# A change to a kernel

A Trainium2 kernel in raw Bass. Each change is traced through the code before it is run; then its result is given, and at the end why.

## The inputs

From the reference program:

~~~python
D_MODEL = 1024
BATCH = 1
SEQ = 1024
DEPTH = 1
N_MEM = 256
HEAD_DIM = 64
MIX_WIDTH = D_MODEL
NSA_HEADS = (MIX_WIDTH // 2) // HEAD_DIM
NSA_KV_GROUPS = 2
NSA_HPG = NSA_HEADS // NSA_KV_GROUPS
NSA_WIDTH = NSA_HEADS * HEAD_DIM
NSA_KV_WIDTH = NSA_KV_GROUPS * HEAD_DIM
CMP_BLOCK = 32
CMP_STRIDE = 16
CMP_HIDDEN = 2 * HEAD_DIM
SEL_BLOCK = 64
SEL_TOPK = 8
WINDOW = 512
Q_BLOCK = 128
RET_HEADS = (MIX_WIDTH - NSA_WIDTH) // HEAD_DIM
RET_WIDTH = RET_HEADS * HEAD_DIM
RET_CHUNK = 128
ROPE_BASE = 10000.0
PROJ_WIDTH = NSA_WIDTH + 6 * NSA_KV_WIDTH + 3 * NSA_HEADS + 4 * RET_WIDTH
PROJ_SPLIT_POINTS = (NSA_WIDTH, NSA_WIDTH + 6 * NSA_KV_WIDTH,
                     NSA_WIDTH + 6 * NSA_KV_WIDTH + 3 * NSA_HEADS)
MEM_HEADS = 4
MEM_WIDTH = MEM_HEADS * HEAD_DIM
N_GROUPS = 4
EXPERTS_PER_GROUP = 8
N_EXPERTS = N_GROUPS * EXPERTS_PER_GROUP
TOP_K_IN_GROUP = 2
EXPERT_FF = D_MODEL // 4
MOE_BLOCK = 128
EPS = 1e-6
NEG_INF = -1e30
FORCE_SCORE = 1e9
~~~

The reference program's inputs, by name, type and shape:

~~~text
x: float32 [1, 1024, 1024]
mem: float32 [1, 256, 1024]
mix_norm: float32 [1, 1024]
w_in: float32 [1, 1024, 3352]
nsa_q_norm: float32 [1, 64]
nsa_kcmp_norm: float32 [1, 64]
nsa_ksel_norm: float32 [1, 64]
nsa_kwin_norm: float32 [1, 64]
cmp_pos_k: float32 [1, 32, 64]
cmp_pos_v: float32 [1, 32, 64]
cmp_k_w1: float32 [1, 2048, 128]
cmp_k_w2: float32 [1, 128, 64]
cmp_v_w1: float32 [1, 2048, 128]
cmp_v_w2: float32 [1, 128, 64]
nsa_out_norm: float32 [1, 512]
ret_out_norm: float32 [1, 512]
w_out: float32 [1, 1024, 1024]
mem_x_norm: float32 [1, 1024]
mem_kv_norm: float32 [1, 1024]
mem_wq: float32 [1, 1024, 256]
mem_wkv: float32 [1, 1024, 512]
mem_q_norm: float32 [1, 64]
mem_k_norm: float32 [1, 64]
mem_wo: float32 [1, 256, 1024]
ffn_norm: float32 [1, 1024]
router_group_w: float32 [1, 1024, 4]
router_group_b: float32 [1, 4]
router_expert_w: float32 [1, 4, 1024, 8]
router_expert_b: float32 [1, 4, 8]
exp_w_gate: float32 [1, 32, 1024, 256]
exp_w_up: float32 [1, 32, 1024, 256]
exp_w_down: float32 [1, 32, 256, 1024]
~~~

## The kernel

This version passes the check below. Parts that the changes do not touch are left out, as marked.

~~~python
from contextlib import ExitStack
import numpy as np
import concourse.bass as bass
from concourse import mybir
F32 = mybir.dt.float32
F32R = mybir.dt.float32r
BF16 = mybir.dt.bfloat16
I32 = mybir.dt.int32
ALU = mybir.AluOpType
ACT = mybir.ActivationFunctionType
AX = mybir.AxisListType
P = 128
D = 1024
S = 1024
KT = D // P
NT = S // P
HD = 64
# ... lines 18 to 21 left out
NMEM = 256
# ... lines 23 to 28 left out
NE = 32
EG = 8
FF = 256
MAXI = 48
SLOTS = 4
RING = 6
ROWS_RING = 5
AHEAD = 5
STEPS = 3
ROUNDS = NE // SLOTS - 1
BASE = 4 + STEPS * ROUNDS
TURNS_MAX = ROUNDS + MAXI - BASE
NONE = 1 << 20
# ... lines 42 to 49 left out
    at, places = 0, {}
# ... lines 51 to 58 left out
                    ("place", 1), ("tile", 16), ("item", 48), ("thr4", 4)])
class Chain:
    def __init__(self, eng, sem, base=0):
        self.eng, self.sem, self.base, self.n = eng, sem, base, 0
# ... lines 63 to 74 left out
def bc(ap, shape):
    return ap.to_broadcast(shape)
# ... lines 77 to 81 left out
def phase_project(nc, m, io):
    with ExitStack() as st:
        sem = phase_semaphores(nc, m)
        sb = lambda n, s, d=F32: st.enter_context(nc.sbuf_tensor(n, s, d))
        ps = lambda n: st.enter_context(nc.psum_tensor(n, [P, 512], F32))
# ... lines 87 to 111 left out
        yp, sp_ = ps("yp"), ps("stp")
# ... lines 113 to 119 left out
        w, home, at = {}, {}, 0
# ... lines 121 to 130 left out
        with nc.Block() as block:
# ... lines 132 to 177 left out
            def _(act):
# ... lines 179 to 194 left out
                def keep_q(i):
# ... lines 196 to 202 left out
                    for g in range(NG):
                        for odd in range(2):
                            r, to = slice(HD * g, HD * g + HD), slice(HD * odd, HD * odd + HD)
# ... lines 206 to 250 left out
            def _(pool):
# ... lines 252 to 260 left out
                def split(i):
                    pool.wait_ge(s["evac"], 5 * i + 5)
                    for b, t in enumerate((m.ksT, m.kwT)):
                        nc.gpsimd.tensor_copy(t[:, :, bass.ts(i, P)], kt[:, b]).then_inc(s["split"], 1)
                        pool.wait_ge(s["split"], 4 * i + 2 * b + 1)
                        nc.gpsimd.tensor_tensor(t[HD:P, :, bass.ts(i, P)], kt[HD:P, b], t[HD:P, :, bass.ts(i, P)],
                                                ALU.subtract).then_inc(s["split"], 1)
                        pool.wait_ge(s["split"], 4 * i + 2 * b + 2)
# ... lines 269 to 380 left out
            def _(pe):
                def turn(bank, pieces):
                    for k, p in enumerate(pieces):
                        last = nc.tensor.transpose(tp[bank][:, k * P:(k + 1) * P], p, m.c("ident"))
                    last.then_inc(s["turned"], 1)
# ... lines 386 to 474 left out
        for half in range(2):
# ... lines 476 to 487 left out
def phase_attend(nc, m, io):
    T = 2
    units = list(attention_units())
    before = list(m.taken)
    m.taken.clear()
    with ExitStack() as st:
        sem = phase_semaphores(nc, m)
        sb = lambda n, s, d=F32: st.enter_context(nc.sbuf_tensor(n, s, d))
        at_ = lambda a, n: m.arena[:, a:a + n]
# ... lines 497 to 515 left out
        hT = sb("memT", [P, KT, NMEM])
# ... lines 517 to 564 left out
        def place(j, k, n):
            if j % 2 == 0:
                return pT_sel[:, k:k + n]
            return pT_win[:, k:k + n] if k < 4 else pT_last[:, 0:n]
# ... lines 569 to 587 left out
        with nc.Block() as block:
# ... lines 589 to 638 left out
            def _(pe):
                def scores(u):
# ... lines 641 to 654 left out
                    for first, last_, at in score_parts(n):
                        put = lambda a, b: dst[:, at + a - first:at + b - first]
# ... lines 657 to 670 left out
                def turn(u):
                    pe.wait_ge(s["expd"], u + 1)
                    for j, (k, n) in enumerate(pieces[u]):
                        f = first_piece[u] + j
                        if f >= 2:
                            pe.wait_ge((s["evac0"], s["evac1"])[f % 2], f // 2)
                        for b in range(n):
                            last = nc.tensor.transpose(tp[f % 2][:, b * P:(b + 1) * P],
                                                       probs[u % 2][:, (k + b) * P:(k + b + 1) * P], m.c("ident"))
                        last.then_inc(s["turned"], 1)
# ... lines 681 to 697 left out
                def back(j):
# ... lines 699 to 846 left out
            def evacuate(eng, copy, u, parity, sem_):
                h, at = units[u][2], u // NH
                for j, (k, n) in enumerate(pieces[u]):
                    f = first_piece[u] + j
                    if f % 2 == parity:
                        eng.wait_ge(s["turned"], f + 1)
# ... lines 853 to 859 left out
            def _(act):
                def softmax(u):
                    p, i, h, branch, _, n = units[u]
                    act.wait_ge(s["nmax"], u + 1)
                    if u >= 2:
                        act.wait_ge(s["turned"], first_piece[u - 1])
                    if u % PER == 0 and p >= 2:
                        act.wait_ge(s["weighed"], p - 1)
# ... lines 868 to 871 left out
                def take(j):
# ... lines 873 to 875 left out
                    nc.scalar.activation(oT[:], ov[j % 2][:], ACT.Copy).then_inc(s["taken"], 1)
# ... lines 877 to 893 left out
                def compressed_keys():
                    act.wait_ge(c["turned"], 1)
                    act.wait_ge(c["cleared"], 1)
                    for half in range(2):
                        r = slice(HD * half, HD * half + HD)
                        nc.scalar.activation(m.kcT[r, :, half, 0:NCR],
                                             K0[r, 256:256 + 2 * NCR].rearrange("p (g c) -> p g c", g=NG),
                                             ACT.Copy, scale=m.gcol[r, 5:6]).then_inc(c["kcT"], 1)
# ... lines 902 to 911 left out
                nc.scalar.activation(qhi[0][:], qT[:].rearrange("p a b q -> p (a b) q"),
                                     ACT.Copy).then_inc(s["qsplit"], 1)
                for u in range(SLOTS_USED):
                    n = chosen_at(u, 12)
                    if n is not None:
                        act.wait_ge(c["nturned"], n + 1)
                        act.wait_ge(c["cleared"], 1)
                        nc.scalar.activation(m.notselT[0:NSEL, chosen[n] - m.first_sel],
                                             K0[0:NSEL, 0:NG * P].rearrange("p (g q) -> p g q", g=NG),
                                             ACT.Copy).then_inc(c["nevac"], 1)
# ... lines 922 to 943 left out
                    if k is not None:
# ... lines 945 to 950 left out
                        nc.scalar.activation(cpT[k % 2], K1.rearrange("p (k q) -> p k q", k=4),
                                             ACT.Copy).then_inc(c["pevac"], 1)
                    k = choice_at(u, 8)
                    if k is not None:
                        act.wait_ge(c["outed"], k + 1)
                        nc.scalar.activation(gcmp[CHOICE[k]], K1, ACT.Copy).then_inc(c["kept"], 1)
            @block.gpsimd
            def _(pool):
                def split(p):
                    pool.wait_ge(s["q_in"], 64 * (p + 1))
                    pool.wait_ge(s["qsplit"], 2 * p)
                    if p >= 2:
                        pool.wait_ge(s["scored"], PER * (p - 1))
                    q = qT[:].rearrange("p a b q -> p (a b) q")
                    nc.gpsimd.tensor_copy(qhi[p % 2][:], q).then_inc(s["qsplit"], 1)
                    pool.wait_ge(s["qsplit"], 2 * p + 1)
                    nc.gpsimd.tensor_tensor(qlo[p % 2][:], q, qhi[p % 2][:], ALU.subtract).then_inc(s["qsplit"], 1)
# ... lines 968 to 971 left out
                for u in range(SLOTS_USED):
                    if u == 0:
# ... lines 974 to 976 left out
                        nc.gpsimd.memset(m.kcT[:], 0.0).then_inc(c["cleared"], 1)
# ... lines 978 to 1003 left out
                    if k is not None:
                        i = CHOICE[k]
                        pool.wait_ge(c["kept"], k + 1)
                        g3 = m.gate[:, i * 24:(i + 1) * 24].rearrange("p (h c) -> p c h", c=3)
                        nc.gpsimd.tensor_tensor(heads(gcmp[i]), heads(gcmp[i]), bc(g3[:, 0, :].unsqueeze(2), [P, NH, HD]),
                                                ALU.mult).then_inc(c["gated"], 1)
# ... lines 1010 to 1013 left out
            def _(dve):
                done = Chain(dve, s["chain"])
                def maximum(u):
                    n = units[u][5]
                    dve.wait_ge(s["scored"], u + 1)
                    nc.vector.tensor_reduce(nmax[:, u % 4:u % 4 + 1], score_view(u),
                                            AX.XY if n == 5 else AX.X, ALU.max, negate=True).then_inc(s["nmax"], 1)
                def weigh(j):
# ... lines 1022 to 1024 left out
                    if branch == 0:
                        dve.wait_ge(s["expd"], PER * (p + 1))
                        done(nc.vector.reciprocal(w[b][:], den[b][:]))
                        nc.vector.tensor_tensor(w[b][:].rearrange("p (c h) -> p c h", c=2),
                                                w[b][:].rearrange("p (c h) -> p c h", c=2), g3[:, 1:3, :],
                                                ALU.mult).then_inc(s["weighed"], 1)
                        dve.wait_ge(s["weighed"], p + 1)
# ... lines 1032 to 1037 left out
                def finish(p, step):
# ... lines 1039 to 1041 left out
                    elif step == 2:
                        dve.wait_ge(c["gated"], turn_of[TILES[p]] + 1)
# ... lines 1044 to 1082 left out
                def compressed():
# ... lines 1084 to 1090 left out
                    dve.wait_ge(c["cleared"], 1)
# ... lines 1092 to 1188 left out
def phase_mix(nc, m, io, out):
# ... lines 1190 to 1192 left out
        for X, t in step:
            use[X, t] = f
            f += TURNS[X]
    before = list(m.taken)
    m.taken.clear()
    with ExitStack() as st:
        sem = phase_semaphores(nc, m)
        sb = lambda n, s, d=F32: st.enter_context(nc.sbuf_tensor(n, s, d))
# ... lines 1201 to 1204 left out
        ps = lambda n, w=512: st.enter_context(nc.psum_tensor(n, [P, w], F32))
# ... lines 1206 to 1222 left out
        s = {n: sem("x_" + n) for n in (
# ... lines 1224 to 1226 left out
        o_in = [sem("x_o0"), sem("x_o1")]
# ... lines 1228 to 1233 left out
        with nc.Block() as block:
            @block.sync
            def _(sp):
                def load(t):
                    if t >= 2:
                        sp.wait_ge(s["turned"], use["A", t - 2] + 2)
# ... lines 1240 to 1252 left out
                for step in range(1, len(steps)):
# ... lines 1254 to 1260 left out
                    if 0 <= t < NT:
                        sp.wait_ge(s["x2"], 2 * t + 2)
                        sp.wait_ge(s["rsE"], t + 1)
                        sp.wait_ge(s["cleared"], 2)
                        sp.dma_start(rv[t], row(t)).then_inc(s["kept"], 16)
                        sp.dma_start(av[t], x1(t)).then_inc(s["kept"], 16)
# ... lines 1267 to 1271 left out
                sp.wait_ge(s["kept"], 32 * NT)
                sp.wait_ge(s["late_in"], 32)
            @block.tensor
            def _(pe):
                def turn(X, t):
                    f = use[X, t]
                    src = dict(A=lambda k: o[t % 2][:, k * P:(k + 1) * P], B=lambda k: h1[t % 2][:, k * P:(k + 1) * P],
                               C=lambda k: qn[:, k * P:(k + 1) * P],
                               D=lambda k: pr[:].rearrange("p h c -> p (h c)")[:, k * P:(k + 1) * P],
                               E=lambda k: om[:, k * P:(k + 1) * P], F=lambda k: h3[:, k * P:(k + 1) * P])[X]
                    if X == "A":
                        pe.wait_ge(*loaded(t))
                    else:
                        ready, n = dict(B=(s["h1"], 1), C=(s["qn"], 1), D=(s["expd"], MH), E=(s["om"], 1), F=(s["h3"], 1))[X]
                        pe.wait_ge(ready, n * (t + 1))
                    for j in range(TURNS[X]):
                        if f + j >= 2:
                            pe.wait_ge(s["evac"], f + j - 1)
                        for k in range(4 if TURNS[X] == 2 else 2):
                            last = nc.tensor.transpose(tp[(f + j) % 2][:, k * P:(k + 1) * P], src(4 * j + k),
                                                       m.c("ident"))
                        last.then_inc(s["turned"], 1)
# ... lines 1294 to 1350 left out
            def _(act):
                counts = dict(A=(s["mmA"], 2), B=(s["mmB"], 1), C=(s["mmC"], 1), D=(s["mmD"], 1), E=(s["mmE"], 2), F=(s["mmF"], 1))
                def evac(X, t):
# ... lines 1354 to 1357 left out
                    for j in range(TURNS[X]):
                        act.wait_ge(s["turned"], f + j + 1)
# ... lines 1360 to 1363 left out
                def work(X, t):
# ... lines 1365 to 1370 left out
                    elif X == "B":
                        act.wait_ge(s["mmB"], t + 1)
                        nc.scalar.activation(qraw[:], qb[:, 0:256], ACT.Copy).then_inc(s["qraw"], 1)
# ... lines 1374 to 1403 left out
            def _(pool):
                nc.gpsimd.memset(others[:, :, D + 1:ROW], 0.0).then_inc(s["cleared"], 1)
                nc.gpsimd.memset(m.row0[:, D + 1:ROW], 0.0).then_inc(s["cleared"], 1)
# ... lines 1407 to 1416 left out
            def _(dve):
                done = Chain(dve, s["chain"])
                def residual(t, mm, mark):
                    for half in range(2):
                        c = slice(512 * half, 512 * half + 512)
                        dve.wait_ge(mm, 2 * t + half + 1)
                        nc.vector.tensor_tensor(x1(t)[:, c], x1(t)[:, c], pj[half][:], ALU.add).then_inc(mark, 1)
                        dve.wait_ge(mark, 2 * t + half + 1)
# ... lines 1425 to 1441 left out
                def work(X, t):
# ... lines 1443 to 1445 left out
                    elif X == "H":
# ... lines 1447 to 1450 left out
                        if t >= 2:
                            dve.wait_ge(s["turned"], use["B", t - 2] + 2)
                        nc.vector.scalar_tensor_tensor(h1[t % 2], x1(t), rsA[:], gx[:], ALU.mult,
                                                       ALU.mult).then_inc(s["h1"], 1)
                    elif X == "B":
# ... lines 1456 to 1460 left out
                        if t:
                            dve.wait_ge(s["turned"], use["C", t - 1] + 1)
# ... lines 1463 to 1470 left out
                    elif X == "D":
                        dve.wait_ge(s["mmD"], t + 1)
                        if t:
                            dve.wait_ge(s["turned"], use["E", t - 1] + 1)
# ... lines 1475 to 1478 left out
                    elif X == "G":
# ... lines 1480 to 1483 left out
                        if t:
                            dve.wait_ge(s["turned"], use["F", t - 1] + 2)
# ... lines 1486 to 1515 left out
def spread(t):
    n = MAXI - BASE
    return t[:, BASE:BASE + STEPS * n].rearrange("p (o j) -> p o j", j=STEPS)[:, :, 1]
def phase_experts(nc, m, io, out):
    with ExitStack() as st:
# ... lines 1521 to 1529 stand in the diff
        hot = m.spare[:, NE * NE:NE * NE + 2 * NT * NE].rearrange("p (k t e) -> p k t e", k=2, t=NT)
        prod = m.spare[:, NE * NE + 2 * NT * NE:].rearrange("p (k t e) -> p k t e", k=2, t=NT)
        diag, less, named = [m.spare[0:NE, k * NE:(k + 1) * NE] for k in range(3)]
# ... lines 1533 to 1538 left out
        at, row = [free[:, k:k + 2 * NT].rearrange("p (k t) -> p k t", k=2) for k in (32, 48)]
        item = m.item
        lead = free[:, 0:4 * NT].rearrange("p (t g) -> p t g", g=4)
        rhot, hits = m.rhot, m.hits
        tok, small = [free[:, k:k + MAXI] for k in (2 * P, 2 * P + MAXI)]
        PART = NT // 2
        flat = lambda t: t.rearrange("p k t -> p (k t)")
# ... lines 1546 to 1565 stand in the diff
        wm = ps("ewm")
# ... lines 1567 to 1576 stand in the diff
        FIXED = 4 + STEPS * AHEAD
        FIRST = 4 + SLOTS * AHEAD
        def nth(b, j):
            return j if b is None else STEPS * b + FIXED + j
        def turn(b, j, size):
            n = j if b is None else FIXED + j
            return n // size + 1 if b is None else b + n // size + 1
        def place(b, j, size):
# ... lines 1585 to 1592 stand in the diff
            return turn(b, j, STEPS)
        def after(b, j):
            if b is None:
                return (None, j + 1) if j < FIXED - 1 else (0, 0)
            return (b, j + 1) if j < STEPS - 1 else (b + 1, 0)
# ... lines 1598 to 1621 left out
        with nc.Block() as block:
            @block.sync
            def _(sp):
                def expert(at):
                    return sp.value_load(m.experts[0:1, at], min_val=0, max_val=NE - 1)
                def load(wait, n, experts, part):
# ... lines 1628 to 1651 left out
                with sp.Fori(0, last) as b:
# ... lines 1653 to 1657 left out
                    load("down", nth(b, 1) + 1, looped(b + 1, 1), load_down)
                load("down", nth(last, 0), looped(last, 2), load_down)
            @block.gpsimd
            def _(pool):
                def row_of(b, j):
                    return m.rows[:, bass.ds(nth(b, j), 1)]
                def gather(b, j, freed=None):
# ... lines 1665 to 1671 stand in the diff
                    nc.gpsimd.tensor_copy(idx[k][:], row_of(b, j)).then_inc(s["idx"], 1)
                    pool.wait_ge(s["idx"], n + 1)
# ... lines 1674 to 1718 stand in the diff
                for j in range(4, ROWS_RING):
                    gather(None, j)
                for n in range(FIXED):
                    ahead = n + ROWS_RING
                    if ahead < FIXED + STEPS:
# ... lines 1724 to 1753 stand in the diff
                    pool.wait_ge(kept[j], 16 * (last + used(0, j)))
                for k in range(ROWS_RING):
                    if k not in [place(0, j, ROWS_RING) for j in range(STEPS)]:
                        pool.wait_ge(got[k], 16 * len(range(k, FIXED, ROWS_RING)))
            @block.tensor
            def _(pe):
                def turn_x(b, j):
                    k = place(b, j, ROWS_RING)
                    pe.wait_ge(got[k], 16 * turn(b, j, ROWS_RING))
                    for half in range(2):
# ... lines 1764 to 1767 left out
                        last.then_inc(s["turned"], 1)
                def gates(b, j):
                    n = nth(b, j)
                    pe.wait_ge(s["xT0"], 4 * n + 4)
                    pe.wait_ge(s["xT1"], n + 1)
# ... lines 1773 to 1778 left out
                    last.then_inc(s["gated"], 1)
                def down(b, j, n):
                    pe.wait_ge(s["hT"], n + 1)
# ... lines 1782 to 1785 left out
                    for half in range(2):
                        for c in range(2):
                            for slot, _, r in lanes(b, j):
                                last = nc.tensor.matmul(yp[half][r, :], hT[:, c, r],
                                                        down_w[slot][:, c, 512 * half:512 * half + 512],
                                                        start=c == 0, stop=c == 1)
                    last.then_inc(s["down"], 1)
                def turn_h(b, j):
                    pe.wait_ge(s["h"], nth(b, j) + 1)
                    for c in range(2):
# ... lines 1796 to 1804 stand in the diff
                def map_rows():
                    pe.wait_ge(rs["ihot"], 2)
                    for n in range(2 * NT):
                        pe.wait_ge(rs["rhot"], n // PART + 1)
                        last = nc.tensor.matmul(rm[:, 0:2 * MAXI], rhot[:, n, :], ihot[:, n].rearrange("p a i -> p (a i)"),
# ... lines 1810 to 1826 left out
                rows = both[:].rearrange("p t e -> p (t e)")
                nc.tensor.matmul(tot[:, 0:256], m.c("ones"), rows, start=True, stop=True).then_inc(rs["counted"], 1)
                nc.tensor.matmul(pp[:, 0:256], m.c("before"), rows, start=True, stop=False)
# ... lines 1830 to 1848 left out
                down(last, 2, nth(last, 2))
            @block.scalar
            def _(act):
                def take_x(b, j):
                    act.wait_ge(s["turned"], 2 * nth(b, j) + 1)
# ... lines 1854 to 1875 stand in the diff
                act.wait_ge(rs["gs"], 1)
                nc.scalar.activation(gs[:], gs[:], ACT.Exp).then_inc(rs["shares"], 1)
# ... lines 1878 to 1884 stand in the diff
                def take_x(b, j):
                    dve.wait_ge(s["turned"], 2 * nth(b, j) + 2)
                    tt(xT[:, 4:8, :], tp[1][:].rearrange("p (k q) -> p k q", k=4),
                       bc(m.gainT[:, 4:8].unsqueeze(2), [P, 4, P]), ALU.mult).then_inc(s["xT1"], 1)
                tt, ts, red = nc.vector.tensor_tensor, nc.vector.tensor_scalar, nc.vector.tensor_reduce
                def body(b, j):
                    n = nth(b, j)
                    dve.wait_ge(s["silu"], n + 1)
                    dve.wait_ge(got[place(b, j, ROWS_RING)], 16 * turn(b, j, ROWS_RING))
# ... lines 1894 to 1896 left out
                    if b is None and j == 0:
                        item_rows()
                        done(nc.vector.memset(wrow[:], 0.0))
                        token_weights()
                    elif b is None and j == 1:
                        row_weights()
# ... lines 1903 to 1923 stand in the diff
                    done(nc.vector.tensor_reduce(gw[:], m.gexp[:], AX.X, ALU.add))
                    done(nc.vector.reciprocal(gw[:], gw[:]))
                    done(nc.vector.tensor_scalar(rec[:], m.dexp[:], 1.0, None, ALU.add))
                    done(nc.vector.reciprocal(rec[:], rec[:]))
                    done(nc.vector.tensor_tensor(wts[:, 0, :], gw[:], rec[:], ALU.mult))
                    done(nc.vector.tensor_tensor(wts[:, 1, :], wts[:, 0, :], m.dexp[:], ALU.mult))
                    done(nc.vector.tensor_copy(part[0][:], wts))
                    done(nc.vector.tensor_tensor(left, wts, part[0][:], ALU.subtract))
# ... lines 1932 to 1957 stand in the diff
                    done(red(m.listed[:, 0:n], versus[:, 0:n], AX.X, ALU.add))
# ... lines 1959 to 1980 stand in the diff
                by_hot = lambda t, e: tt(t.rearrange("p t (g e) -> p t g e", g=4),
                                         bc(m.ghot[:].unsqueeze(3), [P, NT, 4, EG]),
                                         bc(e.unsqueeze(2), [P, NT, 4, EG]), ALU.mult)
                done(tt(eboth, m.ehot[:, 0], m.ehot[:, 1], ALU.add))
                by_hot(both, eboth).then_inc(rs["both"], 1)
                for k in range(2):
                    done(by_hot(hot[:, k], m.ehot[:, k]))
                tt(gs[:], m.lg[:, :, 0:4], bc(m.gmax[:].unsqueeze(2), [P, NT, 4]), ALU.subtract).then_inc(rs["gs"], 1)
# ... lines 1989 to 1995 stand in the diff
                done(red(cnt, tot[:, 0:256].rearrange("p (t e) -> p e t", t=NT), AX.X, ALU.add))
                done(stt(key, cnt, float(NE), m.c("tie"), ALU.mult, ALU.add))
                by_group = key.rearrange("p (g e) -> p g e", g=4)
                done(red(low[:], by_group, AX.X, ALU.min))
                done(tt(rank.rearrange("p (g e) -> p g e", g=4), by_group, bc(low[:].unsqueeze(2), [P, 4, EG]),
                        ALU.is_equal))
# ... lines 2002 to 2006 left out
                ts(less, key[0:NE, :], col[0:NE, :], None, ALU.is_lt).then_inc(rs["keyed"], 1)
# ... lines 2008 to 2013 left out
                tt(rhot[:, 0:NT], bc(m.c("iota").unsqueeze(1), [P, NT, P]),
                   bc(row[:, 0, :].unsqueeze(2), [P, NT, P]), ALU.is_equal).then_inc(rs["lead"], 1)
# ... lines 2016 to 2021 left out
                pairs = m.pairs
# ... lines 2023 to 2026 left out
                def token_of(n, out_):
# ... lines 2028 to 2032 left out
                    else:
                        stt(out_, tok[:, 0:n], -1.0, small[:, 0:n], ALU.add, ALU.add).then_inc(rs["early"], 1)
# ... lines 2035 to 2053 left out
                ts(m.experts[:, 0:NE], tot[:, 256 + NE:256 + 2 * NE], -1.0, None, ALU.add).then_inc(rs["named"], 1)
# ... lines 2055 to 2079 left out
                tt(hits[:], bc(m.c("item").unsqueeze(1), [P, 2 * NT, MAXI]),
                   bc(flat(item[:]).unsqueeze(2), [P, 2 * NT, MAXI]), ALU.is_equal).then_inc(rs["hit"], 1)
                dve.wait_ge(rs["hit"], 1)
                for k, value in enumerate(("place", "tile")):
                    tt(ihot[:, :, k], hits[:], bc(m.c(value).unsqueeze(2), [P, 2 * NT, MAXI]),
                       ALU.mult).then_inc(rs["ihot"], 1)
                for b in range(2 * NT // PART):
                    c = slice(b * PART, (b + 1) * PART)
                    tt(rhot[:, c], bc(m.c("iota").unsqueeze(1), [P, PART, P]),
                       bc(flat(row)[:, c].unsqueeze(2), [P, PART, P]), ALU.is_equal).then_inc(rs["rhot"], 1)
                done(ts(m.rounds[:], ovend[:, NE - 1:NE], float(ROUNDS - 1 - AHEAD), None, ALU.add))
                def item_rows():
                    dve.wait_ge(rs["mapped"], 1)
                    token_of(MAXI, None)
# ... lines 2094 to 2100 stand in the diff
        sem = lambda n: st.enter_context(nc.semaphore(n))
        m = Memory()
        dram = lambda n, s: nc.dram_tensor(n, s, F32, kind="Internal").ap()
        m.q_d = dram("q_d", [NT, P, 512])
        m.oc_d = dram("oc_d", [S, D])
        m.x_d = dram("x_d", [S, ROW])
# ... lines 2107 to 2115 left out
        m.first_in = sem("first_in")
# ... lines 2117 to 2120 left out
        m.w1_in, m.w2_in, m.pos_in = [sem("w1_k_in"), sem("w1_v_in")], sem("w2_in"), sem("pos_in")
        m.ret_out = sem("ret_out")
        m.w_out_in, m.wq_in, m.wo_in = sem("w_out_in"), sem("wq_in"), sem("wo_in")
        m.w_sem, m.down_sem = [[sem(f"{n}_sem{k}") for k in range(RING)] for n in ("w", "down")]
# ... lines 2125 to 2134 left out
        m.down = [slot(k)[:, KT * 2 * FF:W] for k in range(SLOTS)]
# ... lines 2136 to 2165 left out
        m.down += [m.tail[:, 0:W - GATEUP], m.spare]
        m.gexp, m.dexp = sb("gexp", [P, NT, 4]), sb("dexp", [P, NT])
        m.pair, m.pairs, m.nth, m.second, m.side, m.ovend = [
            sb("r" + n, [P, NE]) for n in "pair pairs nth second side ovend".split()]
# ... lines 2170 to 2176 stand in the diff
    t = np.zeros((P, NEARLY), np.float32)
    at = lambda n: slice(EARLY[n][0], EARLY[n][0] + EARLY[n][1])
    i = np.arange(P)
    t[:, at("ident")] = np.eye(P)
# ... lines 2181 to 2188 left out
    at = lambda n: slice(MIDDLE[n][0], MIDDLE[n][0] + MIDDLE[n][1])
# ... lines 2190 to 2209 left out
def late_tables():
    t = np.zeros((P, NLATE), np.float32)
    at = lambda n: slice(LATE[n][0], LATE[n][0] + LATE[n][1])
# ... lines 2213 to 2219 left out
    nth = e - e // EG - 1
# ... lines 2221 to 2234 left out
def rope_tables():
    half = HD // 2
# ... lines 2237 to 2239 left out
    place = (np.arange(S) % P + 1.0)[:, None, None]
    up, down = np.exp(place * lg[None, :, None]), np.exp(-place * lg[None, :, None]) * HD ** -0.5
    parts = [f(ang)[:, None, :] * w for w in (up, down) for f in (np.cos, np.sin)]
    return np.concatenate([p.reshape(S, NH * half) for p in parts], axis=1).astype(np.float32)
def kernel(**inputs):
# ... lines 2245 to 2247 left out
    rows = lambda v: np.ascontiguousarray(np.broadcast_to(v.reshape(1, -1), (P, v.size)))
# ... lines 2249 to 2286 left out
~~~

## The check

Each version is built for the chip and then run in the instruction-level simulator with its race detector on. The run must end, and the outputs must be finite and agree with the reference within bounds. A version can fail by a data race, a semaphore race, a deadlock, NaN or inf, wrong values, a read of memory that it has not written, or a refusal by the build. The simulator fills memory that was never written with NaN and refuses most reads of bytes that still belong to an earlier tile.

## Change 1, to the kernel above

~~~diff
--- before.py
+++ after.py
@@ -1521,9 +1521,9 @@
         sem = phase_semaphores(nc, m)
         sb = lambda n, s, d=F32: st.enter_context(nc.sbuf_tensor(n, s, d))
         ps = lambda n, w=512: st.enter_context(nc.psum_tensor(n, [P, w], F32))
-        idx, to, put = [[sb(f"e{n}{j}", [P, 1], I32) for j in range(k)] for n, k in (("idx", ROWS_RING), ("to", STEPS), ("put", STEPS))]
-        mark, omark, ymark, bmark, zero, idle = [
-            sb(n, [P, 1], I32) for n in "emark eomark eymark ebmark ezero eidle".split()]
+        idx, put = [[sb(f"e{n}{j}", [P, 1], I32) for j in range(k)] for n, k in (("idx", ROWS_RING), ("put", STEPS))]
+        mark, ymark, bmark, zero, idle = [
+            sb(n, [P, 1], I32) for n in "emark eymark ebmark ezero eidle".split()]
         xg, y = m.xg, m.y
         gs, d = m.gexp, m.dexp
         free = m.early[:, P:]
@@ -1546,20 +1546,15 @@
         xT = m.kmT[:].rearrange("p a b n -> p (a b n)").rearrange("p (k q) -> p k q", k=KT)
         sg, h = m.vm[:, 0, :], m.vm[:, 1, :]
         hT = free[:, 0:2 * P].rearrange("p (k q) -> p k q", k=2)
-        whot = sb("ewh", [P, 2 * NT, 4, MAXI], BF16)
+        whot = sb("ewh", [P, 2 * NT, 3, MAXI], BF16)
         ihot = whot[:].rearrange("p n j i -> p (n j i)")[:, 0:2 * NT * 2 * MAXI].rearrange("p (n a i) -> p n a i", a=2, i=MAXI)
         lhot = ihot.rearrange("p n a i -> p (n a i)")[:, 0:NT * 8].rearrange("p (t a i) -> p t a i", a=2, i=4)
         gw, rec = [sb("e" + n, [P, NT]) for n in ("gw", "rec")]
         wts, left = [free[:, at:at + 2 * NT].rearrange("p (k t) -> p k t", k=2) for at in (450, 450 + 2 * NT)]
-        part = [sb(f"epart{j}", [P, 2, NT], BF16) for j in range(4)]
-        maps = free[:, 2 * P:2 * P + 4 * MAXI].rearrange("p (a i) -> p a i", a=4)
+        part = [sb(f"epart{j}", [P, 2, NT], BF16) for j in range(3)]
+        maps = free[:, 2 * P:2 * P + 3 * MAXI].rearrange("p (a i) -> p a i", a=3)
         wrow = sb("ewrow", [P, 4 + STEPS * TURNS_MAX])
         versus = m.hits[:].rearrange("p n i -> p (n i)")[:, 0:(MAXI - BASE) * NE].rearrange("p (a b) -> p a b", b=NE)
-        ends, owner = sb("eends", [P, 3]), sb("eowner", [P, 14])
-        own3 = free[:, 530:572].rearrange("p (a b) -> p a b", b=3)
-        same = free[:, 572:572 + 3 * (ROUNDS - 1)].rearrange("p (a b) -> p a b", a=3)
-        clash = free[:, 600:600 + 2 * (ROUNDS - 1)].rearrange("p (a b) -> p a b", a=2)
-        settled = sb("esettled", [P, 2, TURNS_MAX], I32)
         tp = [ps("etp0"), ps("etp1")]
         gu, th = ps("egu"), ps("eth")
         yp = [ps("eyp0"), ps("eyp1")]
@@ -1567,10 +1562,10 @@
         pp, tot, rm = yp[0], yp[1], wm
         rs = {n: sem("r_" + n) for n in "gs d shares both counted placed lead led early rhot hit blank ihot mapped keyed ranked laned picked named rowed chain".split()}
         s = {n: sem("e_" + n) for n in (
-            "idx put copied again turned xT0 xT1 gated silu h hturned hT down y mark omark ymark bmark chain whot weighed cleared to "
+            "idx put turned xT0 xT1 gated silu h hturned hT down y mark ymark bmark chain whot weighed cleared "
             "listed blanked").split()}
         got = [sem(f"e_got{k}") for k in range(ROWS_RING)]
-        kept, back = [[sem(f"e_{n}{j}") for j in range(STEPS)] for n in ("kept", "back")]
+        kept = [sem(f"e_kept{j}") for j in range(STEPS)]
         gateup = [t.rearrange("p (k f) -> p k f", k=KT) for t in m.gateup]
         down_w = [t.rearrange("p (k d) -> p k d", k=2) for t in m.down]
         rows_out = out.rearrange("b s d -> (b s) d")
@@ -1585,8 +1580,6 @@
             return (j if b is None else FIXED + j) % size
         def held(b, j):
             return xg[place(b, j, ROWS_RING)]
-        def brought(b, j):
-            return turn(b, j, STEPS) - (2 if buf(b, j) == 2 else 1)
         def buf(b, j):
             return place(b, j + 2, STEPS)
         def used(b, j):
@@ -1665,7 +1658,6 @@
                     n, k = nth(b, j), place(b, j, ROWS_RING)
                     if freed is not None:
                         pool.wait_ge(s["turned"], 2 * freed + 2)
-                        pool.wait_ge(s["copied"], freed + 1)
                         pool.wait_ge(s["h"], freed + 1)
                     if b is not None or j:
                         pool.wait_ge(s["mark"], n)
@@ -1674,45 +1666,30 @@
                     nc.gpsimd.tensor_tensor(mark[:], idx[k][:], idx[k][:], ALU.add).then_inc(s["mark"], 1)
                     nc.gpsimd.indirect_dma_start(xg[k], None, m.x_d, bass.IndirectOffsetOnAxis(idx[k][:], 0),
                                                  bounds_check=S - 1, oob_is_err=False).then_inc(got[k], 16)
-                def settled_at(which, at):
-                    return pool.value_load(settled[0:1, which, at], min_val=16, max_val=16 * TURNS_MAX + 32)
-                def bring(b, j, other=None):
-                    n, k = nth(b, j), buf(b, j)
-                    if b is not None or j >= STEPS:
-                        pool.wait_ge(kept[k], 16 * (used(b, j) - 1) if b is None else 16 * (b + used(0, j) - 1))
-                    if other is not None:
-                        pool.wait_ge(kept[(k + 1) % STEPS], other)
-                    if b is not None or j:
-                        pool.wait_ge(s["omark"], n)
-                    nc.gpsimd.tensor_tensor(omark[:], zero[:], zero[:], ALU.add).then_inc(s["omark"], 1)
-                    nc.gpsimd.tensor_copy(put[k][:], row_of(b, j)).then_inc(s["put"], 1)
-                    if b is None and j < 4:
-                        return
-                    n -= 4
-                    pool.wait_ge(s["copied"], n + 5)
-                    nc.gpsimd.tensor_copy(to[k][:], m.again[:, bass.ds(nth(b, j), 1)]).then_inc(s["to"], 1)
-                    pool.wait_ge(s["to"], n + 1)
-                    if b is not None or j > 4:
-                        pool.wait_ge(s["bmark"], n)
-                    nc.gpsimd.tensor_tensor(bmark[:], to[k][:], to[k][:], ALU.add).then_inc(s["bmark"], 1)
-                    nc.gpsimd.indirect_dma_start(y[k][:], None, rows_out, bass.IndirectOffsetOnAxis(to[k][:], 0),
-                                                 bounds_check=S - 1, oob_is_err=False).then_inc(back[k], 16)
                 def add(b, j):
                     n, k = nth(b, j), buf(b, j)
                     pool.wait_ge(s["y"], n + 1)
-                    pool.wait_ge(s["put"], n + 1)
+                    if b is not None:
+                        pool.wait_ge(kept[(k + 1) % STEPS], 16 * (b + used(0, j) - (0 if k == 1 else 1)))
+                    elif j >= 2:
+                        pool.wait_ge(kept[(k + 1) % STEPS], 16 * used(None, j - 2))
                     if b is not None or j:
                         pool.wait_ge(s["ymark"], n)
                     nc.gpsimd.tensor_tensor(ymark[:], zero[:], zero[:], ALU.add).then_inc(s["ymark"], 1)
+                    nc.gpsimd.tensor_copy(put[k][:], row_of(b, j)).then_inc(s["put"], 1)
+                    pool.wait_ge(s["put"], n + 1)
+                    if b is not None or j:
+                        pool.wait_ge(s["bmark"], n)
+                    nc.gpsimd.tensor_tensor(bmark[:], put[k][:], put[k][:], ALU.add).then_inc(s["bmark"], 1)
                     nc.gpsimd.indirect_dma_start(rows_out, bass.IndirectOffsetOnAxis(put[k][:], 0), y[k][:], None,
-                                                 bounds_check=S - 1, oob_is_err=False).then_inc(kept[k], 16)
+                                                 bounds_check=S - 1, oob_is_err=False,
+                                                 compute_op=ALU.add).then_inc(kept[k], 16)
                 nc.gpsimd.memset(blank[:], 0.0).then_inc(rs["blank"], 1)
                 pool.wait_ge(s["cleared"], 1)
                 pool.wait_ge(rs["early"], 1)
                 pool.wait_ge(s["blanked"], len(xg))
                 gather(None, 0)
                 gather(None, 1)
-                bring(None, 0)
                 gather(None, 2)
                 gather(None, 3)
                 pool.wait_ge(rs["rowed"], 1)
@@ -1724,30 +1701,16 @@
                         gather(*((None, ahead) if ahead < FIXED else (0, ahead - FIXED)), freed=n)
                     r, q = divmod(n - 3, STEPS)
                     if n == 3:
-                        pool.wait_ge(s["again"], 2)
                         pool.wait_ge(s["listed"], 1)
-                    bring(*after(None, n), settled_at(q, slice(r, r + 1)) if n >= 3 and q < 2 else None)
                     add(None, n)
                 last = last_of(pool)
                 with pool.Fori(0, last) as b:
-                    other = settled_at(1, bass.ds(b + AHEAD, 1))
-                    gather(b + 1, 0, freed=nth(b, 0))
-                    bring(b, 1, other)
-                    add(b, 0)
-                    gather(b + 1, 1, freed=nth(b, 1))
-                    bring(b, 2)
-                    add(b, 1)
-                    other = settled_at(0, bass.ds(b + AHEAD + 1, 1))
-                    gather(b + 1, 2, freed=nth(b, 2))
-                    bring(b + 1, 0, other)
-                    add(b, 2)
-                other = settled_at(1, bass.ds(last + AHEAD, 1))
+                    for j in range(STEPS):
+                        gather(b + 1, j, freed=nth(b, j))
+                        add(b, j)
                 gather(last + 1, 0, freed=nth(last, 0))
-                bring(last, 1, other)
-                add(last, 0)
-                bring(last, 2)
-                add(last, 1)
-                add(last, 2)
+                for j in range(STEPS):
+                    add(last, j)
                 for j in range(STEPS):
                     at = place(0, j, ROWS_RING)
                     pool.wait_ge(got[at], 16 * (last + turn(0, j, ROWS_RING) + (1 if j == 0 else 0)))
@@ -1796,9 +1759,9 @@
                         last = nc.tensor.transpose(th[:, c * P:(c + 1) * P], h[:, c * P:(c + 1) * P], m.c("ident"))
                     last.then_inc(s["hturned"], 1)
                 def weigh():
-                    pe.wait_ge(s["whot"], 4)
+                    pe.wait_ge(s["whot"], 3)
                     for n in range(2 * NT):
-                        last = nc.tensor.matmul(wm[:, 0:4 * MAXI], m.rhot[:, n, :],
+                        last = nc.tensor.matmul(wm[:, 0:3 * MAXI], m.rhot[:, n, :],
                                                 whot[:, n].rearrange("p a i -> p (a i)"), start=n == 0,
                                                 stop=n == 2 * NT - 1)
                     last.then_inc(s["weighed"], 1)
@@ -1854,22 +1817,14 @@
                     for c in range(4):
                         nc.scalar.activation(xT[:, c, :], tp[0][:, c * P:(c + 1) * P], ACT.Copy,
                                              scale=m.gainT[:, c:c + 1]).then_inc(s["xT0"], 1)
-                def keep_row(b, j):
-                    k = buf(b, j)
-                    act.wait_ge(got[place(b, j, ROWS_RING)], 16 * turn(b, j, ROWS_RING))
-                    if b is not None:
-                        act.wait_ge(kept[k], 16 * (b + used(0, j) - 1))
-                    elif j >= STEPS:
-                        act.wait_ge(kept[k], 16 * (used(b, j) - 1))
-                    nc.scalar.activation(y[k], held(b, j)[:, 0:D], ACT.Copy).then_inc(s["copied"], 1)
                 def body(b, j):
                     n = nth(b, j)
                     act.wait_ge(s["gated"], n + 1)
+                    act.wait_ge(got[place(b, j, ROWS_RING)], 16 * turn(b, j, ROWS_RING))
                     nc.scalar.activation(sg[:], gu[:, 0:FF], ACT.Silu, scale=held(b, j)[:, D:D + 1]).then_inc(s["silu"], 1)
                     take_x(*after(b, j))
                     act.wait_ge(s["hturned"], n + 1)
                     nc.scalar.activation(hT, th[:, 0:2 * P].rearrange("p (k q) -> p k q", k=2), ACT.Copy).then_inc(s["hT"], 1)
-                    keep_row(*after(b, j))
                 act.wait_ge(rs["blank"], 1)
                 for rows_ in xg:
                     nc.scalar.activation(rows_, bc(blank[:], [P, ROW]), ACT.Copy).then_inc(s["blanked"], 1)
@@ -1878,7 +1833,6 @@
                 act.wait_ge(rs["d"], 1)
                 nc.scalar.activation(d[:], d[:], ACT.Exp).then_inc(rs["shares"], 1)
                 take_x(None, 0)
-                keep_row(None, 0)
                 over_items(act, body)
             @block.vector
             def _(dve):
@@ -1903,21 +1857,18 @@
                         add_y(buf(None, 0), None, 0)
                         lists()
                     elif b is None:
-                        add_y(buf(None, j - 1), brought(None, j - 1) if j > 4 else None, j - 1)
+                        add_y(buf(None, j - 1), used(None, j - 1) - 1 if j > STEPS else None, j - 1)
                     elif j:
-                        add_y(buf(b, j - 1), b + brought(0, j - 1), nth(b, j - 1))
+                        add_y(buf(b, j - 1), b + used(0, j - 1) - 1, nth(b, j - 1))
                     else:
-                        add_y(buf(0, 2), b + brought(0, 2) - 1, nth(b, 0) - 1)
+                        add_y(buf(0, 2), b + used(0, 2) - 2, nth(b, 0) - 1)
                 def add_y(k, uses, n):
                     dve.wait_ge(s["down"], n + 1)
-                    if uses is None:
-                        dve.wait_ge(s["copied"], n + 1)
-                    else:
-                        dve.wait_ge(back[k], 16 * uses)
+                    if uses is not None:
+                        dve.wait_ge(kept[k], 16 * uses)
                     for half in range(2):
                         c = slice(512 * half, 512 * half + 512)
-                        last = nc.vector.scalar_tensor_tensor(y[k][:, c], yp[half][:], wrow[:, bass.ds(n, 1)], y[k][:, c],
-                                                              ALU.mult, ALU.add)
+                        last = nc.vector.tensor_scalar(y[k][:, c], yp[half][:], wrow[:, bass.ds(n, 1)], None, ALU.mult)
                     last.then_inc(s["y"], 1)
                 def token_weights():
                     dve.wait_ge(rs["shares"], 2)
@@ -1932,26 +1883,19 @@
                     done(nc.vector.tensor_copy(part[1][:], left))
                     done(nc.vector.tensor_tensor(left, left, part[1][:], ALU.subtract))
                     done(nc.vector.tensor_copy(part[2][:], left))
-                    for k in range(2):
-                        done(tt(part[3][:, k], m.item[:, k], m.item[:, 1 - k], ALU.is_lt))
-                    for j in range(4):
+                    for j in range(3):
                         nc.vector.tensor_tensor(whot[:, :, j], m.hits[:],
                                                 bc(part[j][:].rearrange("p k t -> p (k t)").unsqueeze(2), [P, 2 * NT, MAXI]),
                                                 ALU.mult).then_inc(s["whot"], 1)
                 def row_weights():
                     dve.wait_ge(s["weighed"], 1)
-                    done(nc.vector.tensor_copy(maps, wm[:, 0:4 * MAXI].rearrange("p (a i) -> p a i", a=4)))
+                    done(nc.vector.tensor_copy(maps, wm[:, 0:3 * MAXI].rearrange("p (a i) -> p a i", a=3)))
                     done(nc.vector.tensor_tensor(maps[:, 0, :], maps[:, 0, :], maps[:, 1, :], ALU.add))
                     done(nc.vector.tensor_tensor(maps[:, 0, :], maps[:, 0, :], maps[:, 2, :], ALU.add))
                     done(nc.vector.tensor_copy(wrow[:, 0:BASE], maps[:, 0, 0:BASE]))
                     done(nc.vector.tensor_copy(spread(wrow), maps[:, 0, BASE:MAXI]))
-                    for again, at_, where in ((m.again[:, 4:BASE], m.rows[:, 4:BASE], slice(4, BASE)),
-                                              (spread(m.again), spread(m.rows), slice(BASE, MAXI))):
-                        nc.vector.scalar_tensor_tensor(again, maps[:, 3, where], float(4 * S), at_, ALU.mult,
-                                                       ALU.add).then_inc(s["again"], 1)
                 def lists():
-                    stt = nc.vector.scalar_tensor_tensor
-                    dve.wait_ge(s["whot"], 4)
+                    dve.wait_ge(s["whot"], 3)
                     n = MAXI - BASE
                     done(tt(versus[:, 0:n], bc(m.ovend[:].unsqueeze(1), [P, n, NE]),
                             bc(m.c("item")[:, 0:n].unsqueeze(2), [P, n, NE]), ALU.is_le))
@@ -1959,22 +1903,6 @@
                     done(ts(m.listed[:, 0:n], m.listed[:, 0:n], float(NE - 1), None, ALU.min))
                     done(nc.vector.tensor_copy(m.experts[:, NE:NE + SLOTS * n].rearrange("p (o f) -> p o f", f=SLOTS),
                                                bc(m.listed[:, 0:n].unsqueeze(2), [P, n, SLOTS])))
-                    done(nc.vector.tensor_copy(ends[:], m.pairs[:].rearrange("p (g e) -> p g e", g=4)[:, 0:3, EG - 1]))
-                    done(stt(ends[:], ends[:], -1.0, m.c("sevens"), ALU.mult, ALU.add))
-                    done(tt(own3, bc(m.c("item")[:, 0:14].unsqueeze(2), [P, 14, 3]),
-                            bc(ends[:].unsqueeze(1), [P, 14, 3]), ALU.is_ge))
-                    done(red(owner[:], own3, AX.X, ALU.add))
-                    n = ROUNDS - 1
-                    done(tt(same[:, 0], owner[:, 1:1 + n], owner[:, 0:n], ALU.is_equal))
-                    done(tt(same[:, 1], owner[:, 7:7 + n], owner[:, 8:8 + n], ALU.is_equal))
-                    done(tt(same[:, 2], owner[:, 1:1 + n], owner[:, 7:7 + n], ALU.is_equal))
-                    done(ts(same, same, -1.0, 1.0, ALU.mult, ALU.add))
-                    for which in range(2):
-                        done(tt(clash[:, which], same[:, which], same[:, 2], ALU.mult))
-                        done(ts(clash[:, which], clash[:, which], 16.0, None, ALU.mult))
-                        base = m.c("settle")[:, which * TURNS_MAX:(which + 1) * TURNS_MAX]
-                        done(nc.vector.tensor_copy(settled[:, which], base))
-                        done(tt(settled[:, which, 1:1 + n], clash[:, which], base[:, 1:1 + n], ALU.add))
                     nc.vector.tensor_copy(idle[:], zero[:]).then_inc(s["listed"], 1)
                 done = Chain(dve, rs["chain"])
                 nc.vector.memset(zero[:], 0).then_inc(s["cleared"], 1)
@@ -1989,7 +1917,6 @@
                 tt(d[:], m.top[:, 1], m.top[:, 0], ALU.subtract).then_inc(rs["d"], 1)
                 done(nc.vector.memset(ones, 1.0))
                 done(nc.vector.memset(m.rows[:], NONE))
-                done(nc.vector.memset(m.again[:], NONE))
                 stt = nc.vector.scalar_tensor_tensor
                 v, fill, second, side, ovend = m.pair, m.nth, m.second, m.side, m.ovend
                 dve.wait_ge(rs["counted"], 1)
@@ -2094,7 +2021,7 @@
                     done(nc.vector.tensor_copy(m.rows[:, 4:BASE], tok[:, 4:BASE]))
                     nc.vector.tensor_copy(spread(m.rows), tok[:, BASE:MAXI]).then_inc(rs["rowed"], 1)
                 last = over_items(dve, body)
-                add_y(buf(0, 2), last + brought(0, 2), nth(last, 2))
+                add_y(buf(0, 2), last + used(0, 2) - 1, nth(last, 2))
 def build(nc, io, out):
     with ExitStack() as st:
         sb = lambda n, s, d=F32: st.enter_context(nc.sbuf_tensor(n, s, d))
@@ -2170,7 +2097,7 @@
         m.rhot, m.hits = sb("rrh", [P, 2 * NT, P], BF16), sb("rhits", [P, 2 * NT, MAXI])
         m.listed = sb("elisted", [P, NE])
         m.experts, m.rounds = sb("experts", [P, SLOTS * (TURNS_MAX + 1)], I32), sb("rounds", [P, 1], I32)
-        m.rows, m.again = [sb(n, [P, 4 + STEPS * (TURNS_MAX + 1)], I32) for n in ("rows", "again")]
+        m.rows = sb("rows", [P, 4 + STEPS * (TURNS_MAX + 1)], I32)
         m.item = sb("ritem", [P, 2, NT])
         phase_experts(nc, m, io, out)
 def early_tables():
~~~

### Trace

1. The hunks, in order.
   - Declarations: `to`, `omark`, `ends`, `owner`, `own3`, `same`, `clash`, `settled` go. `whot` shrinks from 4 planes to 3, `part` from 4 to 3, `maps` from 4 to 3.
   - Semaphores `copied`, `again`, `omark`, `to` and the list `back` go; `kept` stays. `brought` goes.
   - `gather` loses the `copied` wait.
   - Pool: `bring` and `settled_at` go. `add` now fills `put`, waits on `kept[(k + 1) % STEPS]`, and scatters with `compute_op=ALU.add`.
   - The pool loops become `gather` then `add` for each j.
   - PE: `weigh` uses 3 planes and waits `whot` 3.
   - ACT: `keep_row` goes and a `got` wait stands before Silu.
   - DVE: `add_y` writes `y` by `tensor_scalar` and waits on `kept`. The `again` and `lists` work is removed.
   - `m.again` goes from the allocation.

2. Buffer numbering. FIXED = 4 + 3*5 = 19. `buf` is `place(b, j + 2, STEPS)`, so item n uses buffer (n+2)%3: item 0 in 2, 1 in 0, 2 in 1, 3 in 2, 18 in 2, 19 in 0, 20 in 1, 21 in 2. `used` returns `turn(b, j, STEPS)`: n//3 + 1 for the fixed items, and b + 7, 7, 8 for j = 0, 1, 2. Item 19 is the 7th in buffer 0 (1, 4, ..., 19) and item 21 the 8th in buffer 2, so the counts hold.

3. Does the new wait in `add` name the intended transfer?
   - Fixed: j = 2 has k = 1 and waits `kept[2]` at 16*used(None,0) = 16, which is item 0. j = 18 has k = 2 and waits `kept[0]` at 16*6, which is item 16 (1, 4, ..., 16).
   - Loop, b = 0: j = 0 waits `kept[1]` at 16*(7-1) = 96, item 17 being 6th. j = 1 (k == 1) waits `kept[2]` at 16*7, item 18 being 7th. j = 2 waits `kept[0]` at 16*(8-1) = 112, item 19 being 7th.
   - Each further b adds one use per buffer, so a middle trip and `last` follow.

   Every add of n therefore waits for n-2.

4. Can two transfers share one `kept` semaphore in flight? Buffer of n-2 is used next by n+1, whose add is issued by the pool after the wait inside add(n). The DMA hazard of mixed partial increments does not arise, and the value cannot pass 16*m early.

5. Is `put[k]` overwritten while item n-3 still reads it? add(n-1) executed a wait for n-3 on the same pool queue, before the `tensor_copy` of add(n). `bmark` of n-3 was also awaited, since add(n-1) waits `bmark` at n-1. Closed. The new `put` count is one increment per add, with wait n+1. `bmark` and `ymark` count n before each, which matches increments from item 0 on.

6. `y` on DVE. `add_y` for item n waits `kept[k]` for n-3:
   - fixed, j > 3: item 3 waits 16*(2-1), item 0 being the first use of buffer 2. Items 0 to 2 need no wait.
   - loop: item 19 (called with j = 1) waits 6 uses plus b. Item 18 (j = 0) waits b + 8 - 2 = 6; item 18 is the 7th.
   - tail: item 21 waits last + 7.

   All name the previous use. The first writer of `y[k]` is now DVE itself, and both halves cover 1024 columns, so no missing `keep_row` seed is read.

7. Is the operation legal? `nc.vector.tensor_scalar(y[k][:, c], yp[half][:], wrow[:, bass.ds(n, 1)], None, ALU.mult)` has one PSUM tensor input, a [P,1] pointer scalar and an SBUF output. The same pointer was the scalar of the removed instruction. Accumulation during DMA belongs to the GpSimd path by the Trainium skill (DMA page), and this is issued from gpsimd. Both sides are F32: `sb` defaults to F32 for tiles, and `rows_out` is the output, copied without a cast in the removed gather.

8. Does accumulation lose additions? The DMA page warns that accumulates overlapping on the same bytes lose writes, and that an index repeated in one DMA keeps one addend.
   - Within one item: before the change the scatter was a plain write, so a repeated token would already have lost one expert's part. The passing result excludes it on this data; indices of NONE = 1<<20 exceed `bounds_check=S - 1` and are dropped.
   - Items n and n-1 can be in flight together. In the old order `bring(n)` read the old row before `add(n-1)` was issued, so a shared token would have lost the contribution of n-1. The old arrangement therefore needs neighbours to be disjoint. Items 0 to 3 took no read-back at all, so they too must be disjoint.
   - Items n and n-2: waited, step 3. Items n and n-3: waited in add(n-1).

   The old code conditioned some of its n-2 waits on a clash; the new one always waits for n-2. Lost additions are ruled out.

9. Who puts the residual into the output rows? The old route took it from `held(b, j)[:, 0:D]`; the new one needs `out` to hold x1 already. `phase_mix(nc, m, io, out)` receives `out` and does `sp.dma_start(av[t], x1(t))`, then waits `s["kept"]` at 32*NT, which covers both stores of 8 tiles. The definition of `av` is left out, so it cannot be read directly. Still, `row(t)` to `rv` is the other store and the signature takes `out`, so `av` as a view of `out` is what the printed lines indicate. This is the riskiest dependence.

10. Removed `copied` wait in `gather`. Readers of `held` are now PE's transposes (covered by `turned` 2*freed+2) and ACT's Silu scale. DVE awaits `silu` n+1 before producing `h`, and the gather waits `h` freed+1. Covered. The new ACT wait is `got` at 16*turn, the same count PE and DVE take; the next gather into that place follows `h`, so no other increment can meet it.

11. ACT without `keep_row`: is some ordering lost? Silu of n+1 overwrites `sg` after ACT waited `hturned` n+1, which follows `h` of n on DVE. The removed waits reached only transfers at least three items back, so they guarded neither `sg` nor `hT` of the neighbouring item.

12. Deadlock. In the loop `gather(b + 1, j, freed=nth(b, j))` needs `turned` and `h` of that same item; `add(b, j)` then needs `y`, made in the next DVE body. That body's input was gathered one turn earlier, or for the last turn in trip last-1. The first five gathers precede any add. The wait for `listed` at n == 3 is met by `lists()` in body 1. The old add/gather sequence was the same apart from the `bring` calls. No cycle follows. The final waits `16 * (last + used(0, j))` equal the totals.

13. Weights. `whot` with 3 planes has 16*3*48 elements; `ihot` takes 16*2*48 of them. `token_weights` runs after `item_rows()` has waited `mapped`, so the reuse is ordered as before. The matmul writes 144 columns, `maps` spans 256 to 400, and `wts` starts at 450. `whot` is incremented three times, and `weigh` and `lists` wait for 3. `lists` then overwrites `hits` after those reads. Memory only shrinks. The visible uses of `again`, `settled` and `to` are all removed; left-out lines cannot be checked for others.

14. Forecast. No fault is found in counts, reuse or ordering. The riskiest new access is the accumulate into `rows_out`, ordered by `pool.wait_ge(kept[(k + 1) % STEPS], ...)` and seeded by `sp.dma_start(av[t], x1(t))`. The remaining doubt is the unseen definition of `av`. A pass is expected.

Verdict before the run: it passes the check (chance of passing: 84 in 100).

### Result

The version passed the check. It also gave the right result on a Trainium2 chip.

## Why change 1 passed

A near version deadlocked:

~~~text
DeadlockException: Deadlock detected!
simulate(): machine quiescent with 27 timeline(s) still parked — deadlock:
  core 0 I-10793: parked on SemWait { wait: SyncWait { sync_type: semaphore, id: 216, ant_name: Some("e_got4"), wait_mode: sem_ge_reg, wait_value: None, wait_reg: Some("PE_tmp_10694") }, receive_overhead_ns: 29 }
  core 0 I-11117: parked on SemWait { wait: SyncWait { sync_type: semaphore, id: 193, ant_name: Some("e_turned"), wait_mode: sem_ge_reg, wait_value: None, wait_reg: Some("Activation_tmp_11114") }, receive_overhead_ns: 8 }
[cut]
~~~

From that version to this one:

~~~diff
--- before.py
+++ after.py
@@ -1671,5 +1671,5 @@
                     pool.wait_ge(s["y"], n + 1)
                     if b is not None:
-                        pool.wait_ge(kept[(k + 1) % STEPS], 16 * (b + used(0, j) - (0 if k == 2 else 1)))
+                        pool.wait_ge(kept[(k + 1) % STEPS], 16 * (b + used(0, j) - (0 if k == 1 else 1)))
                     elif j >= 2:
                         pool.wait_ge(kept[(k + 1) % STEPS], 16 * used(None, j - 2))
~~~

The easiest place to break is the cross-buffer wait in the looped `add`: `pool.wait_ge(kept[(k + 1) % STEPS], 16 * (b + used(0, j) - (0 if k == 1 else 1)))`. `used(0, j)` is 7, 7, 8 for j = 0, 1, 2. At b = 0, items 19, 20 and 21 wait for 96, 112 and 112, the completions of items 17, 18 and 19. Each is two items back and already issued.

With `k == 2` in that line, item 21 waits for `kept[0]` at 16 * 8 = 128. The eighth use of buffer 0 is item 22, whose `add` stands later on the same Pool queue, so Pool waits on itself. Item 25's `gather`, also later on that queue and into place 4, never issues. The message fits: a register-valued wait on `e_got4` with a `PE_tmp` register is likely `turn_x`, and the wait on `e_turned` is likely ACT's `take_x`. The Pool wait itself and the trip are not printed, so item 25 is likely. The near line also weakens item 20's wait to 96, item 15 in place of item 18; the printed message shows nothing of that effect.

The rule, from the code: a queue must not wait for an increment that only its own later instruction causes. The DMA page supplies the reason for the wait: overlapping accumulates lose additions.

The trace in hindsight. Step 3 decided it; its 96, 112 and 112 recount correctly. Step 1 is too wide in "The `again` and `lists` work is removed": `lists` keeps the expert list and the `listed` increment, and loses only the `settled` part.

Step 10 leaves DVE out of the readers of `held`: its `body` also waits `got`, so it likely reads there in the left-out lines, and the gather's wait on `h` would cover that too.

Step 11 is false in "The removed waits reached only transfers at least three items back": `keep_row(*after(b, j))` also waited `got` for item n+1 itself. The conclusion holds, since `body` now waits `got` before Silu.

Step 12 is false in "gathered one turn earlier" for j = 2: the y of item 21 comes in the body of item 22, gathered by `gather(b + 1, 0)` in the same trip, before that add.

Step 9 rested on the left-out `av`; step 8's disjoint neighbours were inferred from the old code; step 13 noted left-out lines. The result settles these for the tested inputs.

To carry over. When read-back is replaced by accumulating scatters over a buffer ring, compute each cross-buffer wait for every loop position: it must name the last earlier use, never one that the same queue issues later.
